# Attention stage: four rotating slots for the value products in PSUM, and a regrouped order of scores and transposes on the tensor engine

A Trainium2 kernel in raw Bass, reviewed for correctness before it was run.

## The reference

~~~python
import jax, jax.numpy as jnp
from jax import lax
import numpy as np
D_MODEL = 1024
BATCH = 1
SEQ = 256
DEPTH = 1
DEC_BATCH = 1
DEC_SEQ = 1024
PAST_LEN = 128
GRID_W = 64
NA_HEADS = 8
NA_HEAD_DIM = 64
NA_WIDTH = NA_HEADS * NA_HEAD_DIM
NA_KH_MAX = 8
NA_KW = 16
HG_HEADS = 4
HG_HEAD_DIM = 128
HG_WIDTH = HG_HEADS * HG_HEAD_DIM
HG_CHUNK = 64
N_EXPERTS = 16
EC_FACTOR = 2
D_FF = 2 * D_MODEL
IN_WIDTH = 3 * NA_WIDTH + 5 * HG_WIDTH + 2 * D_MODEL
ALPHA = (2 * DEPTH) ** 0.25
BETA = (8 * DEPTH) ** -0.25
LN_EPS = 1e-5
RMS_EPS = 1e-6
NEG_BIG = -1e30
F_MIN = 1e-30
kernel_name = 'hybrid_na_hgrn2_ec_encoder'
def layer_norm(x, g, b):
    xf = x.astype(jnp.float32)
    mu = jnp.mean(xf, axis=-1, keepdims=True)
    var = jnp.mean(jnp.square(xf - mu), axis=-1, keepdims=True)
    return ((xf - mu) * lax.rsqrt(var + LN_EPS)).astype(x.dtype) * g + b
def neighbourhood_attention(q, k, v, rpb):
    B, T, H, dh = q.shape
    rows = T // GRID_W
    kh = min(NA_KH_MAX, rows)
    r = jnp.arange(rows)
    row_idx = jnp.clip(r - kh // 2, 0, rows - kh)[:, None] + jnp.arange(kh)[None, :]
    c = jnp.arange(GRID_W)
    c_start = jnp.clip(c - NA_KW // 2, 0, GRID_W - NA_KW)
    col_mask = (c[None, :] >= c_start[:, None]) & (c[None, :] < c_start[:, None] + NA_KW)
    dr = row_idx - r[:, None] + (NA_KH_MAX - 1)
    dc = jnp.clip(c[None, :] - c[:, None], -(NA_KW - 1), NA_KW - 1) + (NA_KW - 1)
    bias = rpb[:, dr[:, None, :, None], dc[None, :, None, :]].astype(jnp.float32)
    bias = jnp.where(col_mask[None, None, :, None, :], bias, NEG_BIG)
    scale = dh ** -0.5
    def one(args):
        qb, kb, vb = args
        qg = qb.reshape(rows, GRID_W, H, dh)
        kg = kb.reshape(rows, GRID_W, H, dh)[row_idx]
        vg = vb.reshape(rows, GRID_W, H, dh)[row_idx]
        s = jnp.einsum('rqhd,rjkhd->hrqjk', qg, kg, preferred_element_type=jnp.float32) * scale + bias
        p = jax.nn.softmax(s.reshape(H, rows, GRID_W, kh * GRID_W), axis=-1)
        p = p.reshape(s.shape).astype(vb.dtype)
        o = jnp.einsum('hrqjk,rjkhd->rqhd', p, vg)
        return o.reshape(T, H, dh)
    return lax.map(one, (q, k, v))
def lower_bounds(p):
    sm = jax.nn.softmax(p.astype(jnp.float32), axis=0)
    return jnp.cumsum(sm, axis=0) - sm[0:1]
def forget_gates(z, lb):
    z = z.astype(jnp.float32)
    f = lb + (1.0 - lb) * jax.nn.sigmoid(z)
    log_f = jnp.log(jnp.maximum(f, F_MIN))
    k = (1.0 - lb) * jax.nn.sigmoid(-z)
    return k, log_f
def hgrn2_chunk_scan(q, k, v, log_f):
    B, T, H, dk = q.shape
    dv = v.shape[-1]
    n = T // HG_CHUNK
    def chunks(a):
        return a.reshape(B, n, HG_CHUNK, H, a.shape[-1]).transpose(1, 0, 3, 2, 4)
    tri = jnp.tril(jnp.ones((HG_CHUNK, HG_CHUNK), dtype=bool))
    def step(S, inp):
        qc, kc, vc, gc = inp
        b = jnp.cumsum(gc, axis=2)
        o_inter = jnp.einsum('bhtk,bhkv->bhtv', qc * jnp.exp(b), S)
        diff = jnp.where(tri[:, :, None], b[:, :, :, None, :] - b[:, :, None, :, :], NEG_BIG)
        a = jnp.einsum('bhtk,bhsk,bhtsk->bhts', qc, kc, jnp.exp(diff))
        o = o_inter + jnp.einsum('bhts,bhsv->bhtv', a, vc)
        b_last = b[:, :, -1]
        S = jnp.exp(b_last)[..., None] * S + jnp.einsum('bhsk,bhsv->bhkv', kc * jnp.exp(b_last[:, :, None] - b), vc)
        return S, o
    S0 = jnp.zeros((B, H, dk, dv), jnp.float32)
    _, o = lax.scan(step, S0, (chunks(q), chunks(k), chunks(v), chunks(log_f)))
    return o.transpose(1, 0, 3, 2, 4).reshape(B, T, H, dv)
def hgrn2_bidirectional(q, i, z_fwd, z_bwd, lb_fwd, lb_bwd):
    q = q.astype(jnp.float32)
    v = i.astype(jnp.float32)
    k_f, g_f = forget_gates(z_fwd, lb_fwd)
    k_b, g_b = forget_gates(z_bwd, lb_bwd)
    o_f = hgrn2_chunk_scan(q, k_f, v, g_f)
    flip = lambda a: jnp.flip(a, axis=1)
    o_b = flip(hgrn2_chunk_scan(flip(q), flip(k_b), flip(v), flip(g_b)))
    return o_f + o_b
def rms_norm_heads(o, g):
    B, T, H, dv = o.shape
    o = o * lax.rsqrt(jnp.mean(jnp.square(o), axis=-1, keepdims=True) + RMS_EPS)
    return o.reshape(B, T, H * dv) * g.astype(jnp.float32)
def expert_choice_ffn(x, w_router, w_gate, w_up, w_down):
    B, T, D = x.shape
    n_tok = B * T
    cap = EC_FACTOR * n_tok // N_EXPERTS
    xf = x.reshape(n_tok, D)
    aff = jax.nn.softmax((xf @ w_router).astype(jnp.float32), axis=-1)
    gate, idx = lax.top_k(aff.T, cap)
    xs = xf[idx]
    hdn = jax.nn.silu(jnp.einsum('ecd,edf->ecf', xs, w_gate)) * jnp.einsum('ecd,edf->ecf', xs, w_up)
    out = jnp.einsum('ecf,efd->ecd', hdn, w_down) * gate[..., None].astype(x.dtype)
    y = jnp.zeros_like(xf).at[idx.reshape(-1)].add(out.reshape(-1, D))
    return y.reshape(B, T, D)
def trunk(x, ln_in_g, ln_in_b, w_in, na_rpb, hg_lb_fwd, hg_lb_bwd, hg_norm_g,
          w_branch_na, w_branch_hg, w_out, ln1_g, ln1_b, w_router,
          w_gate_e, w_up_e, w_down_e, ln2_g, ln2_b):
    B, T, _ = x.shape
    lb_fwd = lower_bounds(hg_lb_fwd)
    lb_bwd = lower_bounds(hg_lb_bwd)
    sizes = [NA_WIDTH] * 3 + [HG_WIDTH] * 5 + [D_MODEL]
    splits = [int(s) for s in np.cumsum(sizes)]
    heads_na = lambda a: a.reshape(B, T, NA_HEADS, NA_HEAD_DIM)
    heads_hg = lambda a: a.reshape(B, T, HG_HEADS, HG_HEAD_DIM)
    x = layer_norm(x, ln_in_g, ln_in_b)
    for l in range(DEPTH):
        h = x @ w_in[l]
        q_na, k_na, v_na, q_hg, z_f, z_b, i_hg, g_hg, gate_na, gate_hg = jnp.split(h, splits, axis=-1)
        a_out = neighbourhood_attention(heads_na(q_na), heads_na(k_na), heads_na(v_na), na_rpb[l])
        a_out = a_out.reshape(B, T, NA_WIDTH) @ w_branch_na[l]
        o_hg = hgrn2_bidirectional(heads_hg(jax.nn.silu(q_hg)), heads_hg(i_hg), heads_hg(z_f), heads_hg(z_b),
                                   lb_fwd[l].reshape(HG_HEADS, HG_HEAD_DIM),
                                   lb_bwd[l].reshape(HG_HEADS, HG_HEAD_DIM))
        o_hg = rms_norm_heads(o_hg, hg_norm_g[l]).astype(x.dtype)
        r_out = (o_hg * jax.nn.silu(g_hg)) @ w_branch_hg[l]
        mix = jax.nn.sigmoid(gate_na) * a_out + jax.nn.sigmoid(gate_hg) * r_out
        x = layer_norm(ALPHA * x + mix @ w_out[l], ln1_g[l], ln1_b[l])
        y = expert_choice_ffn(x, w_router[l], w_gate_e[l], w_up_e[l], w_down_e[l])
        x = layer_norm(ALPHA * x + y, ln2_g[l], ln2_b[l])
    return x
def setup_inputs(seed: int = 0) -> dict:
    key = jax.random.key(seed)
    ks = jax.random.split(key, 21)
    nrm = lambda k, shape, s: jax.random.normal(k, shape, jnp.float32) * s
    return {
        'x_prompt': nrm(ks[0], (BATCH, SEQ, D_MODEL), 1.0),
        'x_sample': nrm(ks[1], (DEC_BATCH, DEC_SEQ, D_MODEL), 1.0),
        'ln_in_g': 1.0 + nrm(ks[2], (D_MODEL,), 0.02),
        'ln_in_b': nrm(ks[3], (D_MODEL,), 0.02),
        'w_in': nrm(ks[4], (DEPTH, D_MODEL, IN_WIDTH), D_MODEL ** -0.5),
        'na_rpb': nrm(ks[5], (DEPTH, NA_HEADS, 2 * NA_KH_MAX - 1, 2 * NA_KW - 1), 0.1),
        'hg_lb_fwd': nrm(ks[6], (DEPTH, HG_WIDTH), 0.1),
        'hg_lb_bwd': nrm(ks[7], (DEPTH, HG_WIDTH), 0.1),
        'hg_norm_g': 1.0 + nrm(ks[8], (DEPTH, HG_WIDTH), 0.02),
        'w_branch_na': nrm(ks[9], (DEPTH, NA_WIDTH, D_MODEL), NA_WIDTH ** -0.5),
        'w_branch_hg': nrm(ks[10], (DEPTH, HG_WIDTH, D_MODEL), HG_WIDTH ** -0.5),
        'w_out': nrm(ks[11], (DEPTH, D_MODEL, D_MODEL), BETA * D_MODEL ** -0.5),
        'ln1_g': 1.0 + nrm(ks[12], (DEPTH, D_MODEL), 0.02),
        'ln1_b': nrm(ks[13], (DEPTH, D_MODEL), 0.02),
        'w_router': nrm(ks[14], (DEPTH, D_MODEL, N_EXPERTS), D_MODEL ** -0.5),
        'w_gate_e': nrm(ks[15], (DEPTH, N_EXPERTS, D_MODEL, D_FF), D_MODEL ** -0.5),
        'w_up_e': nrm(ks[16], (DEPTH, N_EXPERTS, D_MODEL, D_FF), D_MODEL ** -0.5),
        'w_down_e': nrm(ks[17], (DEPTH, N_EXPERTS, D_FF, D_MODEL), BETA * D_FF ** -0.5),
        'ln2_g': 1.0 + nrm(ks[18], (DEPTH, D_MODEL), 0.02),
        'ln2_b': nrm(ks[19], (DEPTH, D_MODEL), 0.02),
    }
def reference(x_prompt, x_sample, ln_in_g, ln_in_b, w_in, na_rpb, hg_lb_fwd, hg_lb_bwd, hg_norm_g,
              w_branch_na, w_branch_hg, w_out, ln1_g, ln1_b, w_router,
              w_gate_e, w_up_e, w_down_e, ln2_g, ln2_b):
    y_prompt = trunk(x_prompt, ln_in_g, ln_in_b, w_in, na_rpb, hg_lb_fwd, hg_lb_bwd, hg_norm_g,
                     w_branch_na, w_branch_hg, w_out, ln1_g, ln1_b, w_router,
                     w_gate_e, w_up_e, w_down_e, ln2_g, ln2_b)
    y_sample = trunk(x_sample, ln_in_g, ln_in_b, w_in, na_rpb, hg_lb_fwd, hg_lb_bwd, hg_norm_g,
                     w_branch_na, w_branch_hg, w_out, ln1_g, ln1_b, w_router,
                     w_gate_e, w_up_e, w_down_e, ln2_g, ln2_b)
    return (y_prompt, y_sample)
_drawn_inputs = setup_inputs
def setup_inputs(seed=0):
    import zlib
    import numpy as np
    out = dict(_drawn_inputs(seed))
    spreads = {}
    factors = {'ln_in_b': 2.685,
     'na_rpb': 8.0,
     'hg_norm_g': 8.0,
     'ln1_g': 2.685,
     'ln2_g': 8.401,
     'ln2_b': 8.245,
     'ln1_b': 3.423}
    for name, (base, spread) in spreads.items():
        noise = np.random.default_rng([zlib.crc32(name.encode()), seed]).standard_normal(out[name].shape)
        drawn = base * np.exp(spread * noise) if base else spread * noise
        out[name] = __import__('jax').numpy.asarray(drawn.astype(out[name].dtype))
    for name, factor in factors.items():
        out[name] = (out[name] * factor).astype(out[name].dtype)
    return out
~~~

## The kernel before

This version passed the check below.

Parts that the change does not touch are left out, as marked.

~~~python
import math
from contextlib import ExitStack
import concourse.bass as bass
from concourse import mybir
F32 = mybir.dt.float32
F32R = mybir.dt.float32r
I32 = mybir.dt.int32
U32 = mybir.dt.uint32
U8 = mybir.dt.uint8
ACT = mybir.ActivationFunctionType
ALU = mybir.AluOpType
AX = mybir.AxisListType
P = 128
D = 1024
KD = D // P
SEQS = ((0, 256), (256, 1024))
T = 1280
NT = T // P
GRID_W = 64
NA_HEADS, NA_DIM = 8, 64
KH, KW = 8, 16
HG_HEADS = 4
NAW = NA_HEADS * NA_DIM
HGW = HG_HEADS * P
IN_W = 3 * NAW + 5 * HGW + 2 * D
COL_Q, COL_K, COL_V = 0, NAW, 2 * NAW
COL_HQ, COL_ZF, COL_ZB, COL_I, COL_G = (3 * NAW + n * HGW for n in range(5))
COL_GATE = 3 * NAW + 5 * HGW
NE = 16
CAPS = (2 * 256 // NE, 2 * 1024 // NE)
TOK = CAPS[0] + CAPS[1]
FF = 2 * D
NFT = FF // P
ALPHA = 2 ** 0.25
LN_EPS, RMS_EPS = 1e-5, 1e-6
NEG_BIG = -1e30
F_MIN = 1e-30
SLAB = 512
NSLAB = IN_W // SLAB
# ... lines 40 to 48 left out
class Stage:
# ... lines 50 to 53 left out
    def sb(self, name, shape, dt=F32):
        return self.ctx.enter_context(self.nc.sbuf_tensor(f"{self.name}_{name}", shape, dt))
    def ps(self, name, shape, dt=F32):
        return self.ctx.enter_context(self.nc.psum_tensor(f"{self.name}_{name}", shape, dt))
    def sem(self, name):
        self.semaphores.append(self.nc.alloc_semaphore(f"{self.name}_{name}"))
# ... lines 60 to 100 left out
FIRST_BLOCK = SEQS[0][1] // P
GRID_H = SEQS[1][1] // GRID_W
BLOCK_W = P // GRID_H
NBLOCK = GRID_W // BLOCK_W
NEAR = 5
NPROMPT = 6
# ... lines 107 to 109 left out
ORDER = (2, 6, 7, 3, 4, 0, 1, 5)
TURNED = (3, 4, 5)
HALVED = (0, 1)
LATER = (8, 9, 10, 11)
TOKENS = ((0, 512), (512, 512), (1024, 256))
def stage_front(nc, ident, x, g, b, xln, w_in, h, hT, qk, xs, ws, xT_hi, xT_lo, room, carry,
                stored, bias_on_pool, load_pair):
    NB, XB = len(stored), 3
# ... lines 118 to 124 left out
    N = len(units)
# ... lines 126 to 131 left out
    LATE = len(LATER) * KD
    assert ORDER[0] not in TURNED + HALVED and NT + 2 * LATE + 2 <= N and 2 * NT + 3 * (2 * NT - 1) < N
    with ExitStack() as ctx:
# ... lines 135 to 170 left out
        with nc.Block() as block:
# ... lines 172 to 315 left out
            def _(act):
# ... lines 317 to 337 left out
                def evict(i):
# ... lines 339 to 341 left out
                    if m >= NB:
                        act.wait_ge(stored[n], 16 * (m // NB))
                        if m - NB in high:
                            act.wait_ge(copied[(m - NB + 1) % NB], (m - NB + 1) // NB + 1)
                    src = acc[i % NB][:, 0:width(i)]
                    if split[i]:
                        nc.scalar.activation(out[:, n, 0:width(i)].bitcast(F32R), src, ACT.Copy, scale=factor(i))\
                          .then_inc(copied[n], 1)
                    else:
                        nc.scalar.activation(out[:, n, 0:width(i)], src, ACT.Copy).then_inc(copied[n], 1)
                for t in range(NT):
                    copy_x(t)
# ... lines 354 to 370 left out
            def _(dve):
# ... lines 372 to 412 left out
                def evict(i):
# ... lines 414 to 419 left out
                    if m >= NB:
                        dve.wait_ge(stored[n], 16 * (m // NB))
                    src = acc[i % NB][:, 0:width(i)]
                    if split[i]:
                        nc.vector.scalar_tensor_tensor(out[:, n, 0:width(i)].bitcast(F32R), src, factor(i),
                                                       out[:, (m - 1) % NB, 0:width(i)], ALU.mult, ALU.subtract)\
                          .then_inc(copied[n], 1)
                    else:
                        nc.vector.tensor_copy(out[:, n, 0:width(i)], src).then_inc(copied[n], 1)
                def open_tile(t):
                    measure(t)
# ... lines 431 to 449 left out
                        shift(t + 1)
                for v in range(2):
                    weight_lo(1, v)
                for i in range(NT, N):
                    j, t, _ = units[i]
                    if 4 <= t < 6 and j + 1 < len(ORDER):
                        weight_lo(j + 1, t - 4)
                    if i % 2 or split[i]:
                        evict(i)
                    if late_at(i, 1) is not None:
                        late_low(late_at(i, 1))
    return [16 * len(range(n, slot[N], NB)) for n in range(NB)]
KRING = 11
SLOTS = 5
SAMPLE_BIAS = NA_HEADS * GRID_H * NEAR * BLOCK_W
TABLE = SAMPLE_BIAS + NA_HEADS * NPROMPT * GRID_W
def attention_tiles():
    tiles = [(FIRST_BLOCK + b, slice(max(b - 1, 0), min(b + 2, NBLOCK)),
              slice(2, 5, 2) if b == 0 else slice(0, 3, 2) if b == NBLOCK - 1 else slice(1, 4)) for b in range(NBLOCK)]
    return [(t, None, 2 - 2 * t) for t in range(FIRST_BLOCK)] + tiles
def bias_views(table):
    return (table[:, 0:SAMPLE_BIAS].rearrange("p (x h r c) -> p x h r c", x=NEAR, h=NA_HEADS, r=GRID_H),
            table[:, SAMPLE_BIAS:TABLE].rearrange("p (h n c) -> p h n c", h=NA_HEADS, c=GRID_W))
def bias_tables(nc, rpb, padded, near, sb, steps, table, sems):
    zeroed, read, written, loaded, masked, stepped, near_written, near_loaded = sems
    W = 2 * GRID_W - 1
    per = 2 * KH - 1
    n_rows = NA_HEADS * per
    used = NPROMPT + 1
    first = KH // 2
    sample, prompt = bias_views(table)
    at = GRID_W - KW
    def on_pool(pool, wait_turn):
        def spread(head):
            pool.dma_start(padded.ap()[head * used:(head + 1) * used],
                           sb[head * per + first:head * per + first + used, :].unsqueeze(1).to_broadcast([used, GRID_W, W]))\
                .then_inc(written, 16)
        def load(head):
            pool.wait_ge(written, 16 * head + 16)
            for half in range(2):
                row = head * used + 1 - half
                src = bass.AP(padded, offset=row * GRID_W * W + GRID_W - 1,
                              ap=[[W - 1, GRID_W], [GRID_W * W, NPROMPT], [1, GRID_W]])
                pool.dma_start(prompt[half * GRID_W:(half + 1) * GRID_W, head], src).then_inc(loaded, 16)
        def spread_near(c):
            pool.dma_start(near.ap()[c].rearrange("x n c -> n x c"), steps[0:n_rows, :, BLOCK_W - 1 - c:2 * BLOCK_W - 1 - c])\
                .then_inc(near_written, 16)
        def load_near(r):
            top = min(max(r - KH // 2, 0), GRID_H - KH)
            src = bass.AP(near, offset=(top - r + KH - 1) * BLOCK_W,
                          ap=[[NEAR * n_rows * BLOCK_W, BLOCK_W], [per * BLOCK_W, NEAR * NA_HEADS], [1, KH * BLOCK_W]])
            to = sample[r * BLOCK_W:(r + 1) * BLOCK_W, :, :, top:top + KH].rearrange("p x h r c -> p (x h) (r c)")
            pool.dma_start(to, src).then_inc(near_loaded, 16)
        nc.gpsimd.memset(sb[0:n_rows, :], 0.0).then_inc(zeroed, 1)
        nc.gpsimd.memset(steps[0:n_rows], -NEG_BIG).then_inc(zeroed, 1)
        nc.gpsimd.memset(table[:, 0:SAMPLE_BIAS], -NEG_BIG).then_inc(zeroed, 1)
        pool.wait_ge(zeroed, 3)
        pool.dma_start(sb[0:n_rows, at:at + 2 * KW - 1], rpb.rearrange("h r c -> (h r) c")).then_inc(read, 16)
        pool.wait_ge(read, 16)
        nc.gpsimd.tensor_scalar(sb[0:n_rows, :], sb[0:n_rows, :], -1.0, None, ALU.mult).then_inc(zeroed, 1)
        pool.wait_ge(zeroed, 4)
        wide = 2 * BLOCK_W - 1
        for x, (low, high) in enumerate(((0, wide), (BLOCK_W - 1, wide), (0, wide), (0, BLOCK_W - 1), (0, wide))):
            begin = at + (0, 0, BLOCK_W, 2 * BLOCK_W, 2 * BLOCK_W)[x]
            nc.gpsimd.tensor_copy(steps[0:n_rows, x, low:high], sb[0:n_rows, begin + low:begin + high]).then_inc(stepped, 1)
        pool.wait_ge(stepped, NEAR)
        for c in range(BLOCK_W):
            spread_near(c)
        for head in range(NA_HEADS):
            wait_turn(head)
            spread(head)
            if head == 0:
                pool.wait_ge(near_written, 16 * BLOCK_W)
            for r in range(2 * head, 2 * head + 2):
                load_near(r)
            load(head)
        pool.wait_ge(near_loaded, 16 * GRID_H)
        pool.wait_ge(loaded, 16 * 2 * NA_HEADS)
        n = 0
        for half in range(2):
            rows = prompt[half * GRID_W:(half + 1) * GRID_W].rearrange("p h n c -> p (h n) c")
            nc.gpsimd.affine_select(out=rows[:, :, 0:at], in_=rows[:, :, 0:at], compare_op=ALU.is_ge, fill=-NEG_BIG,
                                    base=KW // 2, pattern=[[0, NA_HEADS * NPROMPT], [1, at]],
                                    channel_multiplier=-1).then_inc(masked, 1)
            n += 1
            pool.wait_ge(masked, n)
            nc.gpsimd.affine_select(out=rows[:, :, KW:], in_=rows[:, :, KW:], compare_op=ALU.is_gt, fill=-NEG_BIG,
                                    base=KW // 2 - KW, pattern=[[0, NA_HEADS * NPROMPT], [-1, at]],
                                    channel_multiplier=1).then_inc(masked, 1)
            n += 1
            pool.wait_ge(masked, n)
    return on_pool
def load_heads_of(sp, qk, hp, q, k_hi, k_lo, done):
    for u in range(2):
        head = slice((2 * hp + u) * NA_DIM, (2 * hp + u + 1) * NA_DIM)
        sp.dma_start(q[:, u, :].bitcast(F32), qk[0, :, head, :].rearrange("v d t -> d v t")).then_inc(done, 16)
        for half, k in enumerate((k_hi, k_lo)):
            sp.dma_start(k[:, u, :].bitcast(F32), qk[1, half, head, :].unsqueeze(1).to_broadcast([NA_DIM, 2, T]))\
              .then_inc(done, 16)
def stage_attention(nc, ident, h, qk, table, aT, pair, pair_in, h_stored, h_stores, stored, load_filler, load_first_head):
    tiles = attention_tiles()
    PAIRS = len(tiles)
    N = 2 * PAIRS
    items = [(hp, u) + tile for hp in range(NA_HEADS // 2) for tile in tiles for u in range(2)]
    G = len(items)
    MAXK = 3 * P
    SLOTS, PSLOTS = 6, 4
    SBANKS, TBANKS = 4, 3
    BANK = 512
    sample_bias, prompt_bias = bias_views(table)
    assert NA_DIM * 2 == P
    with ExitStack() as ctx:
        s = Stage(nc, ctx, "na")
        q, k_hi, k_lo = ([pair[n], s.sb(name, [P, 2, T], F32R)] for n, name in enumerate(("q", "k_hi", "k_lo")))
        q_blocks = s.sb("q_blocks", [P, 2, 2, NBLOCK * P], F32R)
        v = s.sb("v", [P, 2, NT, P])
        sc = s.sb("sc", [P, SLOTS, MAXK])
        pT = s.sb("pT", [P, PSLOTS, MAXK])
        nmax, total, inv = (s.sb(name, [P, SLOTS]) for name in ("nmax", "total", "inv"))
        out = s.sb("out", [P, 2, T])
        s_ps = [s.ps(f"s{m}", [P, BANK]) for m in range(SBANKS)]
        t_ps = [s.ps(f"t{m}", [P, BANK]) for m in range(TBANKS)]
        o_ps = s.ps("o", [P, BANK])
        loaded, v_in = s.sems("loaded", 2), s.sems("v_in", 2)
        qk_done, biased, exp_done, inverted, normed = (s.sem(n) for n in ("qk_done", "biased", "exp", "inverted", "normed"))
        p_turned, p_copied, pv_done, o_copied = (s.sem(n) for n in ("p_turned", "p_copied", "pv_done", "o_copied"))
        q_grouped = s.sem("q_grouped")
        def queries_of(hp, u, t):
            return q[hp % 2][:, u, t * P:(t + 1) * P] if t < FIRST_BLOCK else \
                q_blocks[:, hp % 2, u, (t - FIRST_BLOCK) * P:(t - FIRST_BLOCK + 1) * P]
        def keys_of(view, near):
            return view[:, 0:FIRST_BLOCK * P] if near is None else column_blocks(view)[:, near]
        def key_tiles(near):
            return list(range(FIRST_BLOCK)) if near is None else list(range(FIRST_BLOCK + near.start, FIRST_BLOCK + near.stop))
        def count_of(g):
            return len(key_tiles(items[g][3])) * P
        def as_keys(flat, near):
            return flat if near is None else flat.rearrange("p (b n) -> p b n", n=P)
        s.clear_ended()
        with nc.Block() as block:
            @block.sync
            def _(sp):
                def load_qk(hp):
                    w = hp % 2
                    load_heads_of(sp, qk, hp, q[w], k_hi[w], k_lo[w], loaded[w])
                def load_v(hp):
                    cols = slice(COL_V + hp * P, COL_V + (hp + 1) * P)
                    sp.dma_start(v[:, hp % 2, 0:FIRST_BLOCK], h[0:FIRST_BLOCK * P, cols].rearrange("(t p) c -> p t c", p=P))\
                      .then_inc(v_in[hp % 2], 16)
                    grid = h[FIRST_BLOCK * P:T, cols].rearrange("(r b c) n -> b r c n", r=GRID_H, c=BLOCK_W)
                    for b in range(NBLOCK):
                        sp.dma_start(v[:, hp % 2, FIRST_BLOCK + b], grid[b]).then_inc(v_in[hp % 2], 16)
                def store(hp):
                    sp.wait_ge(o_copied, (hp + 1) * PAIRS)
                    sp.dma_start(aT[hp * P:(hp + 1) * P, :], out[:, hp % 2]).then_inc(stored[hp % 2], 16)
                load_v(0)
                load_qk(1)
                load_v(1)
                for hp in range(2, NA_HEADS // 2):
                    sp.wait_ge(pv_done, (hp - 1) * PAIRS)
                    load_qk(hp)
                    load_v(hp)
                    store(hp - 2)
                load_filler(sp)
                sp.wait_ge(qk_done, (NA_HEADS // 2 - 1) * N)
                load_first_head(sp)
                for hp in range(NA_HEADS // 2 - 2, NA_HEADS // 2):
                    store(hp)
            @block.gpsimd
            def _(pool):
                for hp in range(NA_HEADS // 2):
                    w = hp % 2
                    if hp == 0:
                        pool.wait_ge(pair_in, 16 * 6)
                    else:
                        pool.wait_ge(loaded[w], 16 * 6 * ((hp + 1) // 2))
                    if hp >= 2:
                        pool.wait_ge(qk_done, (hp - 1) * N)
                    for u in range(2):
                        nc.gpsimd.tensor_copy(q_blocks[:, w, u].rearrange("p (b r c) -> p b r c", r=GRID_H, c=BLOCK_W),
                                              column_blocks(q[w][:, u])).then_inc(q_grouped, 1)
            @block.tensor
            def _(pe):
                def scores(g):
                    hp, u, t, near, _ = items[g]
                    w = hp % 2
                    if g == 0:
                        pe.wait_ge(pair_in, 16 * 6)
                    if g % N == 0 and hp >= 1:
                        pe.wait_ge(loaded[w], 16 * 6 * ((hp + 1) // 2))
                    if g >= SBANKS:
                        pe.wait_ge(biased, g - SBANKS + 1)
                    if t == FIRST_BLOCK:
                        pe.wait_ge(q_grouped, 2 * hp + u + 1)
                    to = s_ps[g % SBANKS][:, 0:count_of(g)]
                    q_t = queries_of(hp, u, t)
                    nc.tensor.matmul(to, q_t, keys_of(k_hi[w][:, u], near), start=True, stop=False)
                    nc.tensor.matmul(to, q_t, keys_of(k_lo[w][:, u], near), start=False, stop=True).then_inc(qk_done, 1)
                def turn(g):
                    pe.wait_ge(normed, g + 1)
                    if g >= TBANKS:
                        pe.wait_ge(p_copied, g - TBANKS + 1)
                    for c in range(0, count_of(g), P):
                        last = nc.tensor.transpose(t_ps[g % TBANKS][:, c:c + P], sc[:, g % SLOTS, c:c + P], ident[:])
                    last.then_inc(p_turned, 1)
                def values(i):
                    hp, _, _, near, _ = items[2 * i]
                    w = hp % 2
                    pe.wait_ge(p_copied, 2 * i + 2)
                    if i % PAIRS == 0:
                        pe.wait_ge(v_in[w], 16 * (NBLOCK + 1) * (hp // 2 + 1))
                    if i >= 1:
                        pe.wait_ge(o_copied, i)
                    at = key_tiles(near)
                    for n, kt in enumerate(at):
                        for u in range(2):
                            lanes = slice(u * NA_DIM, (u + 1) * NA_DIM)
                            last = nc.tensor.matmul(o_ps[lanes, 0:P], v[:, w, kt, lanes],
                                                    pT[:, (2 * i + u) % PSLOTS, n * P:(n + 1) * P],
                                                    start=(n == 0), stop=(n == len(at) - 1))
                    last.then_inc(pv_done, 1)
                for j in range(G // 2 + 3):
                    for u in range(2):
                        if j < G // 2:
                            scores(2 * j + u)
                        if 2 <= j < G // 2 + 2:
                            turn(2 * (j - 2) + u)
                    if j >= 3:
                        values(j - 3)
            @block.vector
            def _(dve):
                def bias(g):
                    hp, u, t, near, at = items[g]
                    n, count = g % SLOTS, count_of(g)
                    dve.wait_ge(qk_done, g + 1)
                    if g >= SLOTS:
                        dve.wait_ge(p_turned, g - SLOTS + 1)
                    head = 2 * hp + u
                    if near is None:
                        table_of = prompt_bias[:, head, at:at + count // GRID_W, :].rearrange("p n c -> p (n c)")
                    else:
                        table_of = sample_bias[:, at, head].rearrange("p x r c -> p x (r c)")
                    nc.vector.tensor_tensor_reduce(
                        as_keys(sc[:, n, 0:count], near), as_keys(s_ps[g % SBANKS][:, 0:count], near), table_of,
                        1.0, -NEG_BIG, ALU.add, ALU.min, nmax[:, n:n + 1]).then_inc(biased, 1)
                def invert(i):
                    dve.wait_ge(exp_done, 2 * i + 2)
                    both = slice(2 * i % SLOTS, 2 * i % SLOTS + 2)
                    nc.vector.reciprocal(inv[:, both], total[:, both]).then_inc(inverted, 1)
                def norm(g):
                    n, count = g % SLOTS, count_of(g)
                    dve.wait_ge(inverted, g // 2 + 1)
                    nc.vector.tensor_scalar(sc[:, n, 0:count], sc[:, n, 0:count], inv[:, n:n + 1], None, ALU.mult)\
                      .then_inc(normed, 1)
                def copy_o(i):
                    hp, _, t, near, _ = items[2 * i]
                    dve.wait_ge(pv_done, i + 1)
                    if i == 0:
                        for sem, count in zip(h_stored, h_stores):
                            dve.wait_ge(sem, count)
                    if i % PAIRS == 0 and hp >= 2:
                        dve.wait_ge(stored[hp % 2], 16 * (hp // 2))
                    src = o_ps[:, 0:P]
                    if near is None:
                        nc.vector.tensor_copy(out[:, hp % 2, t * P:(t + 1) * P], src).then_inc(o_copied, 1)
                    else:
                        nc.vector.tensor_copy(column_blocks(out[:, hp % 2])[:, t - FIRST_BLOCK],
                                              src.rearrange("p (r c) -> p r c", c=BLOCK_W)).then_inc(o_copied, 1)
                for j in range(G // 2 + 4):
                    if j < G // 2:
                        bias(2 * j)
                    if j >= 4:
                        copy_o(j - 4)
                    if 1 <= j < G // 2 + 1:
                        invert(j - 1)
                        norm(2 * j - 2)
                    if j < G // 2:
                        bias(2 * j + 1)
                    if 1 <= j < G // 2 + 1:
                        norm(2 * j - 1)
            @block.scalar
            def _(act):
                def exp(g):
                    count, n = count_of(g), g % SLOTS
                    act.wait_ge(biased, g + 1)
                    nc.scalar.activation(sc[:, n, 0:count], sc[:, n, 0:count], ACT.Exp, bias=nmax[:, n:n + 1], scale=-1.0,
                                         accum_out=total[:, n:n + 1]).then_inc(exp_done, 1)
                def copy_p(g):
                    act.wait_ge(p_turned, g + 1)
                    if g >= PSLOTS:
                        act.wait_ge(pv_done, (g - PSLOTS) // 2 + 1)
                    nc.scalar.activation(pT[:, g % PSLOTS, 0:count_of(g)], t_ps[g % TBANKS][:, 0:count_of(g)], ACT.Copy)\
                      .then_inc(p_copied, 1)
                for g in range(G + 4):
                    if g >= 4:
                        copy_p(g - 4)
                    if g < G:
                        exp(g)
LEVELS = int(math.log2(P))
HALF = P // 2
GATHERED = LEVELS - 1
CHUNK_GROUPS = [(a, min(4, NT - a)) for a in range(0, NT, 4)]
PAIR_GROUPS = [(a, NT // 2) for a in range(0, NT, NT // 2)]
TAIL = 4
FIRST_HALVES = 8
HALVES_AT = {"pairs": (1, 2, 2, 2, 2, 2, 1, 1), "turned": 1, "added": 2}
def stage_recurrence(nc, ident, h, hT, xs, ws, lb, lb_in, o, room, carry, filling, o_stored,
                     head_in, aT_stored, load_first_weights):
    assert all(first % P == 0 and tokens % P == 0 for first, tokens in SEQS)
    starts = {first // P for first, _ in SEQS}
    ends = {(first + tokens) // P - 1 for first, tokens in SEQS}
    NG, PG = len(CHUNK_GROUPS), len(PAIR_GROUPS)
    ENTRIES = 1 + LEVELS
    STAGES = 1 + LEVELS
    WS, NR, NB = 3, 3, 3
    GC = NT // PG
    PAIRW = GC * HALF
    MASKS = 1 + 2 * GATHERED
    SETUP = 5
    U = len(LATER) * NT
    HERE = U - TAIL
    FWD, BWD = 0, 1
    fw, fx, fw_in, fx_in, fx_half, f_copied, f_stored = filling
    with ExitStack() as ctx:
        s = Stage(nc, ctx, "hg")
        k = [carry[:, 0:2 * T].rearrange("p (d t) -> p d t", d=2), s.sb("k", [P, 2, T])[:]]
        qT = [carry[:, 2 * T:3 * T], room[:, 5 * T + SLAB:6 * T + SLAB]]
        v = [carry[:, 3 * T:4 * T].rearrange("p (c t) -> p c t", c=NT), s.sb("v", [P, NT, P])[:]]
        f = s.sb("f", [P, 2, T])
        F = [room[:, 0:2 * T].rearrange("p (d t) -> p d t", d=2), s.sb("F", [P, 2, T])[:]]
        blocks_of = [T >> n for n in range(1, LEVELS + 1)]
        spans = s.sb("spans", [P, 2 * sum(blocks_of)])
        W = s.sb("W", [P, WS, 2, T])
        kiT = room[:, 2 * T:4 * T].rearrange("p (d c t) -> p d c t", d=2, c=NT)
        S = s.sb("S", [P, 2, NT, P])
        A = room[:, 4 * T:5 * T]
        near = s.sb("near", [P, PG, PAIRW])
        mask = s.sb("mask", [P, GATHERED, PAIRW], U8)
        cols_i, rows_i, xor_i = (W[:, WS - 1, 0, n * PAIRW:(n + 1) * PAIRW].bitcast(I32) for n in range(3))
        below = W[:, WS - 1, 1, 0:PAIRW]
        omlb = s.sb("omlb", [P, 2, HG_HEADS])
        lb_e, lb_r = s.sb("lb_e", [P, 2, HG_HEADS]), s.sb("lb_r", [P, 2, HG_HEADS])
        fout = [room[:, 5 * T:5 * T + SLAB], s.sb("fout", [P, SLAB])[:]]
        ring = [s.ps(f"ring{m}", [P, 512]) for m in range(NR)]
        l_ps = [s.ps(f"l{m}", [P, 512]) for m in range(NB)]
        f_acc = [s.ps(f"facc{m}", [P, SLAB]) for m in range(2)]
        k_in, q_in, v_in = ([first, s.sem(name)] for first, name in zip(head_in, ("k_in1", "q_in1", "v_in1")))
        (iota_done, q_done, z_opened, f_scaled, k_scaled, f_done, q_up, k_up, span_up, summed, k_taken, q_taken, l_mm, a_opened,
         a_done, a_placed, ki_turned, ki_copied, ds_mm, s_made, o_mm, o_copied, chain, lb_ready) = (s.sem(n) for n in (
             "iota_done", "q_done", "z_opened", "f_scaled", "k_scaled", "f_done", "q_up", "k_up", "span_up", "summed",
             "k_taken", "q_taken", "l_mm", "a_opened", "a_done", "a_placed", "ki_turned", "ki_copied", "ds_mm", "s_made", "o_mm",
             "o_copied", "chain", "lb_ready"))
        ki_groups = [(0, a, n) for a, n in CHUNK_GROUPS] + [(1, a, n) for a, n in reversed(CHUNK_GROUPS)]
        made = [sum(c not in (ends, starts)[d] for d, a, n in ki_groups[:m + 1] for c in range(a, a + n))
                for m in range(2 * NG)]
        NS = made[-1]
        points = [("first",)] * FIRST_HALVES
        for hd in range(HG_HEADS):
            points += [(hd, "pairs", e) for e in range(ENTRIES) for _ in range(HALVES_AT["pairs"][e])]
            points += [(hd, name) for name in ("turned", "added") for _ in range(HALVES_AT[name])]
        assert len(points) == 2 * HERE
        def units_until(point):
            n = max((n + 1 for n, other in enumerate(points) if other == point), default=len(points))
            return n // 2
        def turns(view, m, first):
            lanes, (row, _), _ = view.ap
            return bass.AP(view.tensor, offset=view.offset + first * row,
                           ap=[lanes, [2 * m, T // (2 * m)], [m + (row if first == 0 else -row), 2], [1, m]])
        def in_blocks(view, m):
            return view.rearrange("p (b h j) -> p b h j", h=2, j=m)
# ... lines 820 to 841 left out
        with nc.Block() as block:
            @block.sync
            def _(sp):
# ... lines 845 to 870 left out
                def store_head(hd):
                    sp.wait_ge(o_copied, (hd + 1) * NG)
                    sp.dma_start(o[:, hd * P:(hd + 1) * P].rearrange("(t p) c -> p t c", p=P), chunked(A))\
                      .then_inc(o_stored, 16)
# ... lines 875 to 916 left out
            def _(pe):
# ... lines 918 to 940 left out
                def head(hd, w):
# ... lines 942 to 972 left out
                    def turn_keys(n):
# ... lines 974 to 976 left out
                        if n < NR:
                            if hd >= 1:
                                pe.wait_ge(o_copied, (hd - 1) * NG + n + 1)
                        else:
                            pe.wait_ge(ki_copied, hd * 2 * NG + n - NR + 1)
# ... lines 982 to 1019 left out
            def _(act):
# ... lines 1021 to 1090 left out
                def head(hd, w):
# ... lines 1092 to 1108 left out
                    for g, (a, count) in enumerate(CHUNK_GROUPS):
                        act.wait_ge(o_mm, hd * NG + g + 1)
                        nc.scalar.activation(A[:, a * P:(a + count) * P], ring[g % NR][:, 0:count * P], ACT.Copy)\
                          .then_inc(o_copied, 1)
                gates(0, 0)
                for d in range(2):
# ... lines 1115 to 1237 left out
SAMPLE_ROWS, PROMPT_ROW = 32 + NE, 64
AFF_ROWS, AFF_COLS = PROMPT_ROW + NE, SEQS[1][1] // 2
# ... lines 1240 to 1244 left out
MIX_ORDER = [*range(SEQS[0][1] // P, NT), *range(SEQS[0][1] // P)]
SAMPLE_TILES, EARLY_PICKS = SEQS[1][1] // P, 33
JOINT_ROUNDS = range(11, 11 + CAPS[0] // 8)
# ... lines 1248 to 1256 left out
def stage_mix_out(nc, ident, h, aT, o, norm_g, w_na, w_hg, w_out, xln, g, b, w_router, x1, y, affT, best, found_at,
                  room, w_ready, xs, filling, o_stored, load_first_pieces):
    KB = NAW // P
    BLOCKS = 4 * KB
    STAGED = SLOTS + 3
    MIX_BANKS = 3
    U = len(LATER) * NT
    fw, fx, fw_in, fx_in, fx_half, f_copied, f_stored = filling
    with ExitStack() as ctx:
# ... lines 1266 to 1311 left out
        Z = SAMPLE_TILES - 1
# ... lines 1313 to 1365 left out
        with nc.Block() as block:
# ... lines 1367 to 1445 left out
            def _(pe):
                def turn(unit, src, done):
                    wait_bank(pe, unit)
                    for c in range(4):
                        last = nc.tensor.transpose(bank_of(unit)[:, c * P:(c + 1) * P], src[:, c * P:(c + 1) * P],
                                                   ident[:])
                    last.then_inc(done, 1)
# ... lines 1453 to 1990 left out
RAW, HI = 12, 4
QUADS, HALVES = 4, 2
COLS = D // HALVES
STRIP = D // QUADS
PER = 2
KPARTS = KD // PER
INS, DOWNS = 2 * HALVES * KPARTS, NFT // PER
PIECES = INS + DOWNS
SESSION = 2 * KPARTS
SESSIONS = PIECES // SESSION
AHEAD, LEAD = 3, 2
WARM_TURNS = (28, 8)
OVER_MIX, GAP = 4, 16768
NORM_BUFS = 3
CENTRE_SLOTS = [11, 18, 20, 22, 27, 34, 42, 44, 46, 52, 55, 59, 62, 66]
SCALE_SLOTS = [12, 18, 20, 24, 29, 36, 42, 44, 48, 54, 57, 61, 63, 66]
def load_piece(sp, ring, w_ready, w_gate, w_up, w_down, g):
    e, n = divmod(g, PIECES)
    if n < INS:
        half, r = divmod(n, SESSION)
        kind, part = divmod(r, KPARTS)
        src, row, col = (w_gate, w_up)[kind], e * D + part * PER * P, half * D
    else:
        src, row, col = w_down, e * FF + (n - INS) * PER * P, 0
    sp.dma_start(ring[g % RAW][:].rearrange("p (k n) -> p k n", n=D),
                 src[row:row + PER * P, col:col + D].rearrange("(k p) n -> p k n", p=P)).then_inc(w_ready[g % RAW], 16)
def stage_experts(nc, ident, x1, w_gate, w_up, w_down, affT, best, at, gates, picks, gates4, picks4, y, raw, low, between,
                  w_ready, norm_g, norm_b, out):
    CP, CS = CAPS
    G = NE * PIECES
# ... lines 2021 to 2024 left out
    PICKS = 3 * CS // 8 - 1
    with ExitStack() as ctx:
# ... lines 2027 to 2068 left out
        LAST = NE - 1
        FIRST = LAST - 2
# ... lines 2071 to 2682 left out
def build(nc, x, ln_in_g, ln_in_b, w_in, rpb, lb_fwd, lb_bwd, norm_g, w_na, w_hg, w_out, ln1_g, ln1_b, w_router,
          w_gate, w_up, w_down, ln2_g, ln2_b, out):
    def scratch(name, shape):
        return nc.dram_tensor(name, shape, F32).ap()
# ... lines 2687 to 2690 left out
    padded = nc.dram_tensor("padded", [NA_HEADS * (NPROMPT + 1), GRID_W, 2 * GRID_W - 1], F32)
    near = nc.dram_tensor("near", [BLOCK_W, NEAR, NA_HEADS * (2 * KH - 1), BLOCK_W], F32)
    with ExitStack() as ctx:
# ... lines 2694 to 2699 left out
        ctx.enter_context(nc.sbuf_tensor("side_pad", [P, 24], F32, side="right"))
        routing, mix = ctx.enter_context(ExitStack()), ctx.enter_context(ExitStack())
        with ExitStack() as bias:
            b = Stage(nc, bias, "bias")
            table = b.sb("table", [P, TABLE])
            with ExitStack() as under:
                under.enter_context(nc.sbuf_tensor("under_route", [P, 2 * TOK], F32, side="right"))
                wroom = under.enter_context(nc.sbuf_tensor("wroom", [P, SLOTS * D], F32, side="right"))
            pairs = bias.enter_context(ExitStack())
            carry = pairs.enter_context(nc.sbuf_tensor("carry", [P, 2 * KD * SLAB], F32R, side="right"))
# ... lines 2710 to 2722 left out
            fw_in, fx_in = ([nc.alloc_semaphore(f"fill_{name}{n}") for n in range(count)]
                            for name, count in (("fw_in", KRING), ("fx_in", 2)))
            fx_half, f_copied, o_stored = (nc.alloc_semaphore(f"fill_{name}") for name in ("half", "copied", "o_stored"))
            f_stored = [nc.alloc_semaphore(f"fill_stored{n}") for n in range(2)]
# ... lines 2727 to 2734 left out
            def load_first_head(sp):
                with nc.allow_non_contiguous_dma(reason="512 lower bounds, one per partition and head"):
                    for d, src in enumerate((lb_fwd, lb_bwd)):
                        sp.dma_start(lb[:, d, :], src.rearrange("(h p) -> p h", p=P)).then_inc(lb_in, 16)
                k, q, v = (wroom[:, n * T:m * T] for n, m in ((0, 2), (2, 3), (3, 4)))
                for d in range(2):
# ... lines 2741 to 2746 left out
            best, at = (routing.enter_context(nc.sbuf_tensor(f"route_{n}", [AFF_ROWS, TOK], dt, side="right"))
                        for n, dt in (("best", F32), ("at", U32)))
            mix.enter_context(nc.sbuf_tensor("wroom_held", [P, SLOTS * D], F32, side="right"))
            w_in_room = [nc.alloc_semaphore(f"mo_w_ready{n}") for n in range(SLOTS)]
            def load_first_weights(sp, n):
                src = (w_na, w_hg)[n * P // NAW]
                sp.dma_start(wroom[:, n * D:(n + 1) * D], src[n * P % NAW:n * P % NAW + P, :]).then_inc(w_in_room[n], 16)
            stage_recurrence(nc, ident, h, hT, xs, ws, lb, lb_in, o, table[:],
                             wroom[:], filling, o_stored, head_in, aT_stored, load_first_weights)
# ... lines 2756 to 2759 left out
        with ExitStack() as experts:
            m = Stage(nc, experts, "pieces")
            w_ready = m.sems("w_ready", RAW)
            with ExitStack() as shared:
                def piece(n):
                    return shared.enter_context(nc.sbuf_tensor(f"pieces_raw{n}", [P, PER * D], F32))
                shared.enter_context(nc.sbuf_tensor("pieces_head", [P, 16], F32))
                ring = [piece(n) for n in range(OVER_MIX)]
                shared.enter_context(nc.sbuf_tensor("pieces_gap", [P, GAP], F32))
# ... lines 2769 to 2785 left out
def kernel(**inputs):
# ... lines 2787 to 2801 left out
    args = [nc.dram_tensor(name, a.shape, _mybir.dt.from_np(a.dtype), kind="ExternalInput").ap()
            for name, a in arrays.items()]
    args.append(nc.dram_tensor("out", [T, D], _mybir.dt.float32, kind="ExternalOutput").ap())
# ... lines 2805 to 2808 left out
~~~

## The change

The attention stage kept one `o_ps` region for the product of probabilities and values, so the tensor engine could not start a pair's products before the vector engine had copied out the previous pair's. The change divides the 512-column tensor into four 128-column slots through `product_of(i)`, and lets `values` run up to four pairs ahead of `copy_o`. It also issues both heads' scores before both heads' transposes in each trip, so that the vector engine receives its bias work earlier.

~~~diff
--- before.py
+++ after.py
@@ -553,9 +553,9 @@
     items = [(hp, u) + tile for hp in range(NA_HEADS // 2) for tile in tiles for u in range(2)]
     G = len(items)
     MAXK = 3 * P
     SLOTS, PSLOTS = 6, 4
-    SBANKS, TBANKS = 4, 3
+    SBANKS, TBANKS, OSLOTS = 4, 3, 4
     BANK = 512
     sample_bias, prompt_bias = bias_views(table)
     assert NA_DIM * 2 == P
     with ExitStack() as ctx:
@@ -582,8 +582,10 @@
         def key_tiles(near):
             return list(range(FIRST_BLOCK)) if near is None else list(range(FIRST_BLOCK + near.start, FIRST_BLOCK + near.stop))
         def count_of(g):
             return len(key_tiles(items[g][3])) * P
+        def product_of(i):
+            return o_ps[:, i % OSLOTS * P:(i % OSLOTS + 1) * P]
         def as_keys(flat, near):
             return flat if near is None else flat.rearrange("p (b n) -> p b n", n=P)
         s.clear_ended()
         with nc.Block() as block:
@@ -657,23 +659,24 @@
                     w = hp % 2
                     pe.wait_ge(p_copied, 2 * i + 2)
                     if i % PAIRS == 0:
                         pe.wait_ge(v_in[w], 16 * (NBLOCK + 1) * (hp // 2 + 1))
-                    if i >= 1:
-                        pe.wait_ge(o_copied, i)
+                    if i >= OSLOTS:
+                        pe.wait_ge(o_copied, i - OSLOTS + 1)
                     at = key_tiles(near)
                     for n, kt in enumerate(at):
                         for u in range(2):
                             lanes = slice(u * NA_DIM, (u + 1) * NA_DIM)
-                            last = nc.tensor.matmul(o_ps[lanes, 0:P], v[:, w, kt, lanes],
+                            last = nc.tensor.matmul(product_of(i)[lanes], v[:, w, kt, lanes],
                                                     pT[:, (2 * i + u) % PSLOTS, n * P:(n + 1) * P],
                                                     start=(n == 0), stop=(n == len(at) - 1))
                     last.then_inc(pv_done, 1)
                 for j in range(G // 2 + 3):
-                    for u in range(2):
-                        if j < G // 2:
+                    if j < G // 2:
+                        for u in range(2):
                             scores(2 * j + u)
-                        if 2 <= j < G // 2 + 2:
+                    if 2 <= j < G // 2 + 2:
+                        for u in range(2):
                             turn(2 * (j - 2) + u)
                     if j >= 3:
                         values(j - 3)
             @block.vector
@@ -708,9 +711,9 @@
                         for sem, count in zip(h_stored, h_stores):
                             dve.wait_ge(sem, count)
                     if i % PAIRS == 0 and hp >= 2:
                         dve.wait_ge(stored[hp % 2], 16 * (hp // 2))
-                    src = o_ps[:, 0:P]
+                    src = product_of(i)
                     if near is None:
                         nc.vector.tensor_copy(out[:, hp % 2, t * P:(t + 1) * P], src).then_inc(o_copied, 1)
                     else:
                         nc.vector.tensor_copy(column_blocks(out[:, hp % 2])[:, t - FIRST_BLOCK],
~~~

## The check

The check is the build for the chip, then a run in the instruction-level simulator with its race detector on. The run must end, and the outputs must be finite and agree with the reference within bounds. The ways it can end:

A. it passes
B. a data race: two accesses to the same memory (SBUF, PSUM or DRAM) that nothing orders, a PSUM bank conflict among them
C. a semaphore race: a wait that different increments can meet, or an increment or clear that is not ordered with a wait and can change what the wait sees
D. deadlock or hang: instructions wait on each other for ever, whether the build finds the cycle, the simulator stops, or the run times out
E. NaN or inf turns up in an output or on the way
F. wrong values: finite, but they differ from the reference by more than the check allows
G. a read of memory that was never written or still holds another tile's data, or an access out of bounds
H. the build refuses the kernel: no space, an operand or instruction that the hardware rules do not allow, or a check of the builder such as low-precision accumulation
I. the chip stops the program with an error

## The review, before the run

Sizes first. There are ten tiles (two prompt, eight sample blocks), so PAIRS = 10, N = 20, G = 80, with 40 trips of `values` and 40 of `copy_o`. PSUM holds 4 score banks, 3 transpose banks and one `o_ps` of `[P, 512]` fp32, which is 2 KiB per partition. All eight banks are taken, so the four new slots are four column ranges of a single bank.

**`o_ps`, same slot.** `values(i)` writes columns `i % 4 * 128` onward. It waits `pe.wait_ge(o_copied, i - OSLOTS + 1)`, which is i-3, reached when `copy_o(i-4)` completes. `copy_o(i)` waits `pv_done >= i + 1`. Reuse of one slot is therefore ordered in both directions.

**`o_ps`, neighbouring slots.** This place deserves the least trust. The old wait `o_copied >= i` kept the tensor engine off the bank while the vector engine read it. The new wait lets `values(i+1)` start once `o_copied >= i-2`.

Other chains might still put `copy_o(i)` before `values(i+1)`, so they need following:
- `values(i+1)` runs in PE trip j = i+4, after `turn(2i+5)`.
- That transpose needs `norm(2i+5)`, which the vector engine issues in its trip i+3, after `copy_o(i-1)`.
- `scores(2i+9)` needs only `bias(2i+5)`, from vector trip i+2.
- `p_copied >= 2i+4` leads back to `norm(2i+3)`, also from trip i+2.
- `copy_o(i)` is in vector trip i+4, after `bias(2i+8)`. No wait leads from its completion to `values(i+1)`.

So for i = 4, `values(5)` may write columns 128:256 while `copy_o(4)` reads columns 0:128 of the same bank, over all 128 partitions. For `copy_o(0)` the window is wider still: it also waits on `h_stored`, while `values(1)` to `values(3)` need no `o_copied` at all.

Per the Trainium skill's page "PSUM — Partial Sum Buffer", a TensorE write and a VectorE read in the same bank and 32-partition quadrant collide even at disjoint columns, and the guard has to be per bank rather than per address. The two `lanes` halves write partitions 0–63 and 64–127, while `copy_o` reads all four quadrants, so no quadrant separation helps. The overlap is also likely in time: after `scores(2i+8)` the vector engine does one bias and then the copy, while PE does one more score, up to six transposes and then `values(i+1)`.

**Written bits.** `start=(n == 0)` clears the bank's bits in the quadrants written, including bits of older slots, but not their data. Each group finishes before the next starts on in-order PE, so accumulation is safe. The two `u` groups use different quadrants.

**Deadlock from the new PE order.** `scores(2j+1)` now precedes `turn(2j-4)`. It needs `bias(2j-3)`, which needs `turn(2j-9)` from PE trip j-3. On the vector queue before it stand `copy_o(j-6)` (PE trip j-3) and `invert(j-3)`. The latter needs `exp(2j-5)`, behind `copy_p(2j-9)`, again PE trip j-3. There is no cycle.

**Other buffers.**
- `s_ps` is guarded by `biased`, `t_ps` by `p_copied`, `pT` by `pv_done` and `sc` by `p_turned`. These waits are unchanged and independent of the PE order.
- `out`, `v`, `q` and the `k` buffers keep their `stored`, `pv_done` and `qk_done` waits.
- Semaphore totals are unchanged, each with one producing engine: 40 `pv_done`, 40 `o_copied`, 80 each of `qk_done` and `p_turned`.

**Shapes.** `product_of(i)[lanes]` is [64, 128], matching 64 stationary columns and 128 moving columns. `src` is [128, 128], as before. Four slots end exactly at column 512. No arithmetic changes, and every slot is fully written before it is read.

The remaining doubt is whether the detector judges PSUM by bank or by bytes; by bytes alone the change would pass.

A 0.16, B 0.77, C 0.01, D 0.02, E 0.01, F 0.01, G 0.01, H 0.005, I 0.005.

Forecast: B

## The result

The version failed with a data race.

~~~text
PsumBankConflict: PSUM bank conflict (core 0): DVE READ(na_o) and the earlier PE WRITE(na_o) both use PSUM bank 7, partitions 0-31, and nothing orders them: the earlier instruction is PE instruction #2363 and engine DVE is only synchronized with PE instructions through #2354. Two engines may not access one 2048-byte PSUM bank within the same 32-partition quadrant at the same time, reads included and whether or not their bytes overlap (here partitions 0-63 on PE and 0-127 on DVE): the bank is one single-ported RAM per partition and the hardware does not arbitrate. On trn2 the NEFF runs to completion and NRT reports TRAINIUM_NC_ERROR_TYPE_PSUM_COLLISION (NRT_EXEC_COMPLETED_WITH_ERR, code 1004), a colliding read can return corrupted data and a colliding Activation or DVE write is mostly dropped; measured for every pairing of a PE write, an Activation read or write and a DVE read or write in one block, clean across quadrants and across banks. Order the two with a semaphore wait, or put them on different banks. (neuron-cc's scheduler fences such pairs, in a pass concourse does not run; Tile serializes the accesses to each PSUM bank.)
Prior Instruction I-4106 :  PE Matmult out=[dt.float32@na_o_set+128:[[512, 64], [1, 128]]] in=[dt.float32@na_pT_set+896:[[1536, 128], [1, 128]], dt.float32@na_v_set+128:[[2560, 128], [1, 64]]] start_tensor_calc=False stop_tensor_calc=True tile_size=(128, 64) tile_position=(0, 0) 
Current Instruction I-4994 : DVE TensorCopy wait:S[bias_h_stored3]>=448 out=[dt.float32@na_out_set:[[2560, 128], [1, 128]]] in=[dt.float32@na_o_set:[[512, 128], [1, 128]]]  update:S[na_o_copied]++1
~~~

## The repair

A later version passed the same check. Against the failing version:

~~~diff
--- before.py
+++ after.py
@@ -548,49 +548,47 @@
               .then_inc(done, 16)
 def stage_attention(nc, ident, h, qk, table, aT, pair, pair_in, h_stored, h_stores, stored, load_filler, load_first_head):
     tiles = attention_tiles()
     PAIRS = len(tiles)
     N = 2 * PAIRS
     items = [(hp, u) + tile for hp in range(NA_HEADS // 2) for tile in tiles for u in range(2)]
     G = len(items)
     MAXK = 3 * P
     SLOTS, PSLOTS = 6, 4
-    SBANKS, TBANKS, OSLOTS = 4, 3, 4
+    SBANKS, TBANKS, OBANKS = 3, 3, 2
     BANK = 512
     sample_bias, prompt_bias = bias_views(table)
     assert NA_DIM * 2 == P
     with ExitStack() as ctx:
         s = Stage(nc, ctx, "na")
         q, k_hi, k_lo = ([pair[n], s.sb(name, [P, 2, T], F32R)] for n, name in enumerate(("q", "k_hi", "k_lo")))
         q_blocks = s.sb("q_blocks", [P, 2, 2, NBLOCK * P], F32R)
         v = s.sb("v", [P, 2, NT, P])
         sc = s.sb("sc", [P, SLOTS, MAXK])
         pT = s.sb("pT", [P, PSLOTS, MAXK])
         nmax, total, inv = (s.sb(name, [P, SLOTS]) for name in ("nmax", "total", "inv"))
         out = s.sb("out", [P, 2, T])
         s_ps = [s.ps(f"s{m}", [P, BANK]) for m in range(SBANKS)]
         t_ps = [s.ps(f"t{m}", [P, BANK]) for m in range(TBANKS)]
-        o_ps = s.ps("o", [P, BANK])
+        o_ps = [s.ps(f"o{m}", [P, BANK]) for m in range(OBANKS)]
         loaded, v_in = s.sems("loaded", 2), s.sems("v_in", 2)
         qk_done, biased, exp_done, inverted, normed = (s.sem(n) for n in ("qk_done", "biased", "exp", "inverted", "normed"))
         p_turned, p_copied, pv_done, o_copied = (s.sem(n) for n in ("p_turned", "p_copied", "pv_done", "o_copied"))
         q_grouped = s.sem("q_grouped")
         def queries_of(hp, u, t):
             return q[hp % 2][:, u, t * P:(t + 1) * P] if t < FIRST_BLOCK else \
                 q_blocks[:, hp % 2, u, (t - FIRST_BLOCK) * P:(t - FIRST_BLOCK + 1) * P]
         def keys_of(view, near):
             return view[:, 0:FIRST_BLOCK * P] if near is None else column_blocks(view)[:, near]
         def key_tiles(near):
             return list(range(FIRST_BLOCK)) if near is None else list(range(FIRST_BLOCK + near.start, FIRST_BLOCK + near.stop))
         def count_of(g):
             return len(key_tiles(items[g][3])) * P
-        def product_of(i):
-            return o_ps[:, i % OSLOTS * P:(i % OSLOTS + 1) * P]
         def as_keys(flat, near):
             return flat if near is None else flat.rearrange("p (b n) -> p b n", n=P)
         s.clear_ended()
         with nc.Block() as block:
             @block.sync
             def _(sp):
                 def load_qk(hp):
                     w = hp % 2
                     load_heads_of(sp, qk, hp, q[w], k_hi[w], k_lo[w], loaded[w])
@@ -654,25 +652,25 @@
                     for c in range(0, count_of(g), P):
                         last = nc.tensor.transpose(t_ps[g % TBANKS][:, c:c + P], sc[:, g % SLOTS, c:c + P], ident[:])
                     last.then_inc(p_turned, 1)
                 def values(i):
                     hp, _, _, near, _ = items[2 * i]
                     w = hp % 2
                     pe.wait_ge(p_copied, 2 * i + 2)
                     if i % PAIRS == 0:
                         pe.wait_ge(v_in[w], 16 * (NBLOCK + 1) * (hp // 2 + 1))
-                    if i >= OSLOTS:
-                        pe.wait_ge(o_copied, i - OSLOTS + 1)
+                    if i >= OBANKS:
+                        pe.wait_ge(o_copied, i - OBANKS + 1)
                     at = key_tiles(near)
                     for n, kt in enumerate(at):
                         for u in range(2):
                             lanes = slice(u * NA_DIM, (u + 1) * NA_DIM)
-                            last = nc.tensor.matmul(product_of(i)[lanes], v[:, w, kt, lanes],
+                            last = nc.tensor.matmul(o_ps[i % OBANKS][lanes, 0:P], v[:, w, kt, lanes],
                                                     pT[:, (2 * i + u) % PSLOTS, n * P:(n + 1) * P],
                                                     start=(n == 0), stop=(n == len(at) - 1))
                     last.then_inc(pv_done, 1)
                 for j in range(G // 2 + 3):
                     if j < G // 2:
                         for u in range(2):
                             scores(2 * j + u)
                     if 2 <= j < G // 2 + 2:
                         for u in range(2):
@@ -706,19 +704,19 @@
                       .then_inc(normed, 1)
                 def copy_o(i):
                     hp, _, t, near, _ = items[2 * i]
                     dve.wait_ge(pv_done, i + 1)
                     if i == 0:
                         for sem, count in zip(h_stored, h_stores):
                             dve.wait_ge(sem, count)
                     if i % PAIRS == 0 and hp >= 2:
                         dve.wait_ge(stored[hp % 2], 16 * (hp // 2))
-                    src = product_of(i)
+                    src = o_ps[i % OBANKS][:, 0:P]
                     if near is None:
                         nc.vector.tensor_copy(out[:, hp % 2, t * P:(t + 1) * P], src).then_inc(o_copied, 1)
                     else:
                         nc.vector.tensor_copy(column_blocks(out[:, hp % 2])[:, t - FIRST_BLOCK],
                                               src.rearrange("p (r c) -> p r c", c=BLOCK_W)).then_inc(o_copied, 1)
                 for j in range(G // 2 + 4):
                     if j < G // 2:
                         bias(2 * j)
                     if j >= 4:
~~~

## Which parts matter

Each of these was run through the same check:

- the repair without its part at lines 572 to 572 (from `o_ps = s.ps("o", [P, BANK])`) of the failing version: was refused by the build ("IndexError: too many indices for AP: access pattern is 1-dimensional, but 2 were indexed /   line 2746, in build: stage_attention(nc, ident, h, qk, table, aT, pair, pair_in, h_stored, h_stores, aT_stored, load_filler, load_first_head) /   line 631, in stage_attention: @block.tensor")

## Why

**The fault.** `o_ps = s.ps("o", [P, BANK])` is a single 512-column fp32 tensor, which is exactly one 2 KiB PSUM bank. `product_of` cuts it into four column ranges, and the new wait `pe.wait_ge(o_copied, i - OSLOTS + 1)` puts `values(i)` behind `copy_o(i-4)`, the last reader of the same range, but by itself behind no later copy. The old wait `pe.wait_ge(o_copied, i)` had kept `values(i)` behind `copy_o(i-1)`. With it gone, the matmuls of `values(i+1)` and the copy in `copy_o(i)` share the bank and nothing orders them.

**The reported pair.** The vector instruction waits on `bias_h_stored3`, which in this stage only `copy_o(0)` does (`if i == 0`), and reads `na_o_set` at column 0 over 128 partitions.

The PE matmul writes `na_o_set+128`, the range with i % 4 = 1. Its `pT` offset is 896 = 2·384 + 128, so slot 2 and n = 1. With u = 0 on partitions 0–63, this fits `values(1)` in its second key tile. A later trip with the same ranges, `values(21)`, is excluded because it waits for `o_copied >= 18`.

For i = 1 the condition `i >= OSLOTS` is false, so `values(1)` has no `o_copied` wait at all. `copy_o(0)` waits for `pv_done >= 1`, met by `values(0)`, and its latest earlier tie to PE is `bias(8)`, which waits for `qk_done >= 9`. From the second matmul of `scores(8)`, PE issues two matmuls for `scores(9)`, two transposes each for `turn(4)` and `turn(5)`, and then three matmuls up to the reported one. That makes nine instructions, which agrees with #2354 and #2363 if waits take no number of their own. The numbering is inferred; the missing order is stated by the tool.

**The repair.** Three groups of lines work together:
- `o_ps = [s.ps(f"o{m}", [P, BANK]) for m in range(OBANKS)]` gives two tensors, each a whole bank.
- The matmul output `o_ps[i % OBANKS][lanes, 0:P]` and the source `o_ps[i % OBANKS][:, 0:P]` put consecutive pairs on different banks.
- `pe.wait_ge(o_copied, i - OBANKS + 1)` makes `values(i)` wait for `copy_o(i-2)`, the last reader of its bank.

Together with `pv_done >= i + 1`, every write and read of one bank is now ordered, while `values(i+1)` may still run beside `copy_o(i)`. This removes the conflict itself; it does not merely quiet the report.

`SBANKS` falls from 4 to 3 to pay for the extra bank: 3 + 3 + 2 = 8, where 4 + 3 + 2 would be nine of eight. That need is arithmetic; no run isolates it.

The regrouped loops, with both `scores` before both `turn` calls, stand unchanged in the passing version. They are not sufficient to cause the fault. Removing the helper `product_of` is tidying.

**The run of a part.** Without the new `o_ps` line, the build refuses with an IndexError, because `o_ps` is then one tensor and an integer index leaves one dimension. That shows the lines depend on each other. It says nothing about the race.

**Not settled.** The tool message shows one conflict. Other pairs, such as `values(5)` against `copy_o(4)`, follow from the same waits but no run shows them. Keeping `product_of` and restoring the wait for `o_copied >= i` should also order the bank, at the price of the intended overlap (not run).

## On a chip

Yes, when the two accesses fall together in time: the tool message and the Trainium skill's page "PSUM — Partial Sum Buffer" both say that a PE write and a VectorE read in one bank and quadrant raise PSUM_COLLISION (status 1004) and that the read can return wrong data, even at disjoint columns. Whether this kernel's accesses would overlap on a given run was not measured; if the copy starts after PE has finished with the bank, that pair does no harm.

## The review in hindsight

The review named the fault and chose its letter. The deciding step was to treat the four slots as "four column ranges of a single bank" and then to ask about neighbouring slots as well as same-slot reuse.

It also did not stop at the removed wait. It followed `normed`, `biased` and `p_copied` back to their vector trips and concluded: "No wait leads from its completion to `values(i+1)`". It closed the quadrant escape too, since `copy_o` reads all four quadrants while the `lanes` halves write 0–63 and 64–127.

The worked example was `values(5)` against `copy_o(4)`, but it also said that "For `copy_o(0)` the window is wider still" and that `values(1)` to `values(3)` need no `o_copied`. The pair of `values(1)` and `copy_o(0)` is the one the tool reported. The other two are not part of that window: `turn(6)`, ahead of `values(2)` on PE, needs `norm(6)`, which the vector engine issues after `copy_o(0)`, so `values(2)` and `values(3)` come after that copy.

Its remaining doubt, whether the detector judges by bank or by bytes, is answered by the message: by bank and quadrant, "whether or not their bytes overlap".

## What to carry to other kernels

When a change splits one PSUM tensor into rotating slots, check which bank each slot lies in. A reuse wait that counts slots protects a slot's own columns but does not by itself order a write with the copies still pending on the other slots, while a matmul write and a vector read need ordering across the whole bank and quadrant. If producer and consumer are to overlap, give each slot its own bank and make the wait distance equal the number of banks. When a wait is loosened from `i` to `i - n + 1`, follow the other semaphores to see whether any still orders neighbouring trips, and look first at the early trips where the new wait is skipped.
